# A change to a kernel

A Trainium2 kernel in raw Bass. Each change is traced through the code before it is run; then its result is given, and at the end why.

## The inputs

From the reference program:

~~~python
D_MODEL = 1024
BATCH = 1
SEQ = 256
DEPTH = 1
DEC_BATCH = 8
DEC_SEQ = 8
PAST_LEN = 2048
PAGE_SIZE = 128
D_MIX = D_MODEL
CONV_W = D_MIX // 2
CONV_GROUPS = 8
CONV_K = 3
LRU_W = D_MIX - CONV_W
LRU_HEADS = 8
LRU_HEAD_DIM = LRU_W // LRU_HEADS
LRU_CONV_K = 4
LRU_C = 8.0
N_EXPERTS = 32
TOP_K = 4
D_FF = D_MODEL
SWIGLU_LIMIT = 7.0
SWIGLU_ALPHA = 1.702
MOE_BLOCK = 128
LN_EPS = 1e-5
RMS_EPS = 1e-6
DEEPNORM_ALPHA = (2.0 * DEPTH) ** 0.25
DEEPNORM_BETA = (8.0 * DEPTH) ** -0.25
IN_COLS = 3 * CONV_W + 2 * LRU_W
kernel_name = "hybrid_conv_rglru_moe_decoder_step"
~~~

The reference program's inputs, by name, type and shape:

~~~text
x_prompt: float32 [1, 256, 1024]
x_sample: float32 [8, 8, 1024]
state_conv_a: float32 [1, 8, 2, 512]
state_conv_b: float32 [1, 8, 3, 512]
state_lru_h: float32 [1, 8, 512]
w_in: float32 [1, 1024, 2560]
conv_a_w: float32 [1, 3, 512]
conv_b_w: float32 [1, 4, 512]
conv_b_b: float32 [1, 512]
lru_wa: float32 [1, 8, 64, 64]
lru_ba: float32 [1, 512]
lru_wi: float32 [1, 8, 64, 64]
lru_bi: float32 [1, 512]
lru_lambda: float32 [1, 512]
gn_a: float32 [1, 512]
gn_b: float32 [1, 512]
w_out: float32 [1, 1024, 1024]
ln1_g: float32 [1, 1024]
ln1_b: float32 [1, 1024]
router_w: float32 [1, 1024, 32]
router_b: float32 [1, 32]
exp_w_gate: float32 [1, 32, 1024, 1024]
exp_b_gate: float32 [1, 32, 1024]
exp_w_up: float32 [1, 32, 1024, 1024]
exp_b_up: float32 [1, 32, 1024]
exp_w_down: float32 [1, 32, 1024, 1024]
exp_b_down: float32 [1, 32, 1024]
ln2_g: float32 [1, 1024]
ln2_b: float32 [1, 1024]
~~~

## The kernel

This version passes the check below. Parts that the changes do not touch are left out, as marked.

~~~python
import math
from contextlib import ExitStack
import concourse.bass as bass
from concourse import mybir
P = 128
D = 1024
CH = D // P
SEQ = 256
NB, DS = 8, 8
T = SEQ + NB * DS
TILES = [(0, 128), (128, 128), (256, 64)]
CW = 512
CT = CW // P
HIST = 3
SEG = HIST + DS
S0 = HIST + SEQ
FW = S0 + NB * SEG
OW = FW - HIST
NE, TOPK = 32, 4
UT = 64
MAXU = NE + T * TOPK // UT
TABW = MAXU + 2
HALF = D // 2
SLOTW = 4 * D
NSLOT = 6
ALPHA = 2.0 ** 0.25
LIMIT, SWISH = 7.0, 1.702
LN_EPS, RMS_EPS = 1e-5, 1e-6
LRU_C = 8.0
GELU_A, GELU_B = 0.044715, math.sqrt(2.0 / math.pi)
ROW_WA, ROW_WB, ROW_CB, ROW_BA, ROW_BI, ROW_LAM, ROW_GA, ROW_GB = 0, 3, 7, 8, 9, 10, 11, 12
ROW_SA, ROW_SB, ROW_H0, ROWS = 13, 29, 53, 61
OUT_PA, OUT_PB, OUT_PH, OUT_SA, OUT_SB, OUT_SH, OUTS = 0, 2, 5, 6, 22, 46, 54
IN_GROUPS = [(3, 3), (4, 4), (2, 5), (0, 3), (1, 4)]
LRU_BANKS = [(4, 5), (6, 1), (0, 0)]
CONV_BANKS = [(2, 3), (4, 5), (0, 0)]
LOGIT_BANKS = [1, 7, 3]
SUM_BANKS = [(5, 6), (7, 4), (2, 2)]
SUM_ORDER = (0, 1, 2)
PRIOR = [0, 0, 0, 3, 2, 2]
FIRST_BANKS = (4, 5, 6, 7)
NORM_ORDER = (0, 2, 1)
def hybrid_layer(nc, a):
    fp32, bf16 = mybir.dt.float32, mybir.dt.bfloat16
    i32, u32 = mybir.dt.int32, mybir.dt.uint32
    ALU, ACT, AX = mybir.AluOpType, mybir.ActivationFunctionType, mybir.AxisListType
    with ExitStack() as ctx:
        def sb(name, shape, dt=fp32):
            return ctx.enter_context(nc.sbuf_tensor(name, shape, dt))
        def sem(name):
            return ctx.enter_context(nc.semaphore(name))
# ... lines 52 to 80 left out
        AREA = 15600
        area = sb("area", [P, AREA])
        at = [0]
        def carve(parts, *dims):
            n = math.prod(dims)
            v = area[0:parts, at[0]:at[0] + n]
            at[0] += n
            assert at[0] <= AREA, at[0]
            return v if len(dims) == 1 else v.rearrange("p (a b) -> p a b", b=dims[1])
        xl_pad = carve(P, CT, FW)
        cv_pad = carve(P, CT, FW)
# ... lines 92 to 150 left out
        bank = [ctx.enter_context(nc.psum_tensor(f"bank{i}", [P, 512], fp32)) for i in range(8)]
        S = {n: sem(n) for n in (
# ... lines 153 to 159 left out
            "x1t_psum x1t_act part_psum part_ok logit_psum top_ok exp_ok chosen_ok rank_psum "
            "expert_col_ok expert_psum tab_ok bias_in bias_split gu_bias_used down_bias_in gates_T_psum gates_T_ok "
            "hi_ok low_zero parts_ok "
            "sel_ok "
            "gate_done gate_free up_done up_free sig_done glu_ok hid_ok "
            "member_ok gathered rows_ok xu_psum xu_ok hu_psum hu_ok y_done y_ok "
            "gated_ok spread_psum spread_ok combined total_ok "
            "ln2_centred ln2_var ln2_rstd ln2_norm out_dma dve_step act_step pool_step").split()}
        slot_loaded = [sem(f"slot_loaded{i}") for i in range(NSLOT)]
# ... lines 169 to 177 left out
        def slot_src(s, e):
            m = experts[s // 2]
            rows = m[e, (s % 2) * HALF:(s % 2 + 1) * HALF, :] if isinstance(e, int) else \
                m[bass.ds(e, 1), (s % 2) * HALF:(s % 2 + 1) * HALF, :].rearrange("o k n -> (o k) n")
            return rows.rearrange("(p c) n -> p (c n)", p=P)
        def slot(s):
            return ring[:, s, :].rearrange("p (c n) -> p c n", n=D)
        def sample_cols(v_, j):
            w_ = v_[:, j, S0:OW]
            return bass.AP(tensor=w_.tensor, offset=w_.offset, ap=[w_.ap[0], (SEG, NB), (1, DS)])
        @block.sync
        def _(sp):
            for t, (t0, n) in enumerate(TILES):
                src = a["x_prompt"][0, t0:t0 + n, :] if t < 2 else a["x_sample"].rearrange("b s d -> (b s) d")
                sp.dma_start(x[0:n, t, :], src).then_inc(x_in[t], 16)
            for i, (g, s) in enumerate(IN_GROUPS[:3]):
                group = ring[:, s, :].rearrange("p (c n) -> p c n", n=CW)
                if i == 0:
                    for c in range(CH):
                        sp.dma_start(group[:, c, :], w_in_v[:, c, g * CW:(g + 1) * CW])\
                            .then_inc(first_rows[c] if c < CH - 1 else slot_loaded[s], 16)
                    continue
                if i == 1:
# ... lines 201 to 240 left out
            def expert_load(e, before):
                used = sp.value_load(units_through[0:1, before], min_val=1, max_val=MAXU)
                for s in range(NSLOT):
                    sp.wait_ge(half_used[s // 2] if s % 2 == 0 else S[product_done[s // 2]], used)
                    sp.dma_start(ring[:, s, :], slot_src(s, e)).then_inc(slot_loaded[s], 16)
            expert_load(1, slice(0, 1))
            with sp.Fori(2, NE) as e:
                expert_load(e, bass.ds(e - 1, 1))
            for t in (1, 0, 2):
                t0, n = TILES[t]
                sp.wait_ge(ln2_ok[t], 1)
                dst = a["y_prompt"][0, t0:t0 + n, :] if t < 2 else a["y_sample"].rearrange("b s d -> (b s) d")
                sp.dma_start(dst, total[0:n, t, :]).then_inc(S["out_dma"], 16)
            sp.wait_ge(S["out_dma"], 48)
            sp.wait_ge(S["states_dma"], 96)
        @block.gpsimd
        def _(pool):
            g = nc.gpsimd
            step = [0]
            def settle(ins):
                step[0] += 1
                ins.then_inc(S["pool_step"], 1)
                pool.wait_ge(S["pool_step"], step[0])
# ... lines 264 to 274 left out
            g.tensor_copy(iota_s[:, :], iota_i[:, 0:UT]).then_inc(S["consts_ok"], 1)
            g.tensor_scalar(unit_steps[:, :], iota_i[:, 1:T // UT], UT, None, ALU.mult).then_inc(S["consts_ok"], 1)
            pool.wait_ge(S["consts_ok"], 5)
            settle(g.iota(iota_i[:, 0:TABW], pattern=[[UT, TABW]], base=1, channel_multiplier=0))
# ... lines 279 to 291 left out
            def put(col, n, src):
                return g.tensor_copy(states[:, :, col:col + n], src)
            def put_samples(j, col, n, src, first_col):
                return g.tensor_copy(
                    states[:, j, col:col + n * NB].rearrange("p (b k) -> p b k", k=n),
                    src.rearrange("p (b s) -> p b s", s=SEG)[:, :, first_col:first_col + n])
# ... lines 298 to 319 left out
        def _(act):
            s_ = nc.scalar
            step = [0]
            def settle(ins):
                step[0] += 1
                ins.then_inc(S["act_step"], 1)
                act.wait_ge(S["act_step"], step[0])
# ... lines 327 to 336 left out
            for t in range(3):
                act.wait_ge(S["xt_psum"], t + 1)
                if t < 2:
                    s_.copy(xT[:, 4:8, t * P:(t + 1) * P], bank[2 * t + 1][:, :].rearrange("p (c n) -> p c n", c=4))\
                        .then_inc(S["xt_act"], 1)
                else:
                    s_.copy(xT[:, 4:8, 2 * P:T], bank[5][:, 0:256].rearrange("p (c n) -> p c n", c=4))\
                        .then_inc(S["xt_act"], 1)
# ... lines 345 to 356 left out
            def gate_sigmoids(j):
                act.wait_ge(S["gates_psum"], j + 1)
                s_.activation(decay[:, j, :], bank[4][:, 0:OW], ACT.Sigmoid, bias=chan[:, j, ROW_BA:ROW_BA + 1])
                s_.activation(drive[:, j, :], bank[5][:, 0:OW], ACT.Sigmoid, bias=chan[:, j, ROW_BI:ROW_BI + 1])\
                    .then_inc(S["sig_ok"], 1)
# ... lines 362 to 395 left out
            def send_states():
                    act.wait_ge(S["states_psum"], 1)
                    s_.copy(states_out, bank[6][0:OUTS, :]).then_inc(S["states_sb"], 1)
                    act.wait_ge(S["states_sb"], 1)
                    for name, col, n in (("prompt_conv_a", OUT_PA, 2), ("prompt_conv_b", OUT_PB, 3),
                                         ("prompt_lru_h", OUT_PH, 1),
                                         ("sample_conv_a", OUT_SA, 16), ("sample_conv_b", OUT_SB, 24),
                                         ("sample_lru_h", OUT_SH, 8)):
                        dst = a[name][0]
                        if "conv" in name:
                            dst = dst.rearrange("b k c -> (b k) c")
                        act.dma_start(dst, states_out[col:col + n, :]).then_inc(S["states_dma"], 16)
            def x1t(t):
                act.wait_ge(S["x1t_psum"], NORM_ORDER.index(t) + 1)
                if t < 2:
                    for h_ in range(2):
                        last = s_.copy(xT[:, 4 * h_:4 * h_ + 4, t * P:(t + 1) * P],
                                       bank[((2, 3), (4, 5))[t][h_]][:, :].rearrange("p (c n) -> p c n", c=4))
                else:
                    last = s_.copy(xT[:, :, 2 * P:T], bank[0][:, :].rearrange("p (c n) -> p c n", c=CH))
                last.then_inc(S["x1t_act"], 1)
            def logit_parts(t):
                n = TILES[t][1]
                act.wait_ge(S["part_psum"], NORM_ORDER.index(t) + 1)
                if t < 2:
                    s_.copy(logit_part[:, t, :], bank[LOGIT_BANKS[t]][:, 0:n]).then_inc(S["part_ok"], 1)
                else:
                    s_.copy(logit_part[:, t, :].rearrange("p (a n) -> p a n", n=UT),
                            bank[LOGIT_BANKS[t]][:, 0:UT].unsqueeze(1).to_broadcast([P, 2, UT]))\
                        .then_inc(S["part_ok"], 1)
# ... lines 426 to 454 left out
            act.wait_ge(S["gates_T_psum"], 1)
            s_.copy(gates_T, bank[5][0:NE, 0:T]).then_inc(S["gates_T_ok"], 1)
            act.wait_ge(S["tab_ok"], 1)
            n_unit = act.value_load(units_through[0:1, NE - 1:NE], min_val=NE, max_val=MAXU)
            with act.Fori(0, n_unit) as u:
# ... lines 460 to 465 left out
                act.wait_ge(S["spread_psum"], u + 1)
                s_.copy(spread, bank[5][:, 0:T]).then_inc(S["spread_ok"], 1)
                act.wait_ge(S["xu_psum"], u + 2)
                s_.copy(xTu, bank[3][:, :]).then_inc(S["xu_ok"], 1)
                act.wait_ge(S["y_done"], u + 1)
                s_.copy(y_rows, bank[2][:, :]).then_inc(S["y_ok"], 1)
            for t, (t0, n) in enumerate(TILES):
                act.wait_ge(S["ln2_var"], t + 1)
# ... lines 474 to 479 left out
        def _(dve):
            v = nc.vector
            step = [0]
            def settle(ins):
                step[0] += 1
                ins.then_inc(S["dve_step"], 1)
                dve.wait_ge(S["dve_step"], step[0])
# ... lines 487 to 495 left out
            for t in range(3):
                dve.wait_ge(S["xt_psum"], t + 1)
                if t < 2:
                    v.tensor_copy(xT[:, 0:4, t * P:(t + 1) * P], bank[2 * t][:, :].rearrange("p (c n) -> p c n", c=4))\
                        .then_inc(S["xt_dve"], 1)
                else:
                    v.tensor_copy(xT[:, 0:4, 2 * P:T], bank[4][:, 0:256].rearrange("p (c n) -> p c n", c=4))\
                        .then_inc(S["xt_dve"], 1)
# ... lines 504 to 510 left out
            dve.wait_ge(S["lam_exp"], 1)
            v.tensor_scalar(w, q, 1.0, None, ALU.add).then_inc(S["lam_w"], 1)
            dve.wait_ge(S["lam_w"], 1)
            settle(v.tensor_scalar(d, w, -1.0, None, ALU.add))
            settle(v.tensor_scalar(rec, d, 1e-30, None, ALU.max))
            settle(v.reciprocal(rec, rec))
            settle(v.tensor_tensor(rec, rec, q, ALU.mult))
            settle(v.tensor_scalar(extra, d, 0.0, None, ALU.is_equal))
            settle(v.tensor_tensor(extra, extra, q, ALU.mult))
            dve.wait_ge(S["lam_ln"], 1)
# ... lines 521 to 523 left out
            settle(v.tensor_tensor(res, res, extra, ALU.add))
            v.tensor_scalar(lam8[:, 0, :], res, -LRU_C, None, ALU.mult)
            v.tensor_scalar(lam8[:, 1, :], res, LRU_C, None, ALU.mult).then_inc(S["lam_ok"], 1)
            dve.wait_ge(S["hist_ok"], CT)
            dve.wait_ge(S["pads_ok"], 1)
# ... lines 529 to 553 left out
            def masked_v(j):
                dve.wait_ge(S["proj_done"], 3 * CT + j + 1)
                v.tensor_tensor(cv_pad[:, j, HIST:S0], bank[j][:, 0:SEQ], gate_c[:, j, 0:SEQ], ALU.mult)\
                    .then_inc(S["cv_ok"], 1)
                v.tensor_tensor(cv_pad[:, j, S0:FW].rearrange("p (b s) -> p b s", s=SEG)[:, :, HIST:SEG],
                                bank[j][:, SEQ:T].rearrange("p (b s) -> p b s", s=DS),
                                gate_c[:, j, SEQ:T].rearrange("p (b s) -> p b s", s=DS), ALU.mult)\
                    .then_inc(S["cv_ok"], 1)
# ... lines 562 to 590 left out
            def conv_a_tile(j):
                dve.wait_ge(S["cv_ok"], 2 * (j + 1))
                settle(v.tensor_scalar(conv_a[:, j, :], cv_pad[:, j, 1:1 + OW], chan[:, j, ROW_WA:ROW_WA + 1],
                                       None, ALU.mult))
                for k in range(1, 3):
                    last = v.scalar_tensor_tensor(conv_a[:, j, :], cv_pad[:, j, 1 + k:1 + k + OW],
                                                  chan[:, j, ROW_WA + k:ROW_WA + k + 1], conv_a[:, j, :],
                                                  ALU.mult, ALU.add)
                    if k == 1:
                        settle(last)
                last.then_inc(S["conv_ok"], 1)
            def gated_a(j):
                dve.wait_ge(S["proj_done"], 4 * CT + j + 1)
                dve.wait_ge(S["gained_ok"], j + 1)
                for dst, conv, s in ((mixT[:, j, :], conv_gained, "bank_dve"),
                                     (plain_a[:, j, 0:T], conv_a, "plain_ok")):
                    v.tensor_tensor(dst[:, 0:SEQ], bank[j][:, 0:SEQ], conv[:, j, 0:SEQ], ALU.mult)
                    v.tensor_tensor(dst[:, SEQ:T].rearrange("p (b s) -> p b s", s=DS),
                                    bank[j][:, SEQ:T].rearrange("p (b s) -> p b s", s=DS), sample_cols(conv, j),
                                    ALU.mult).then_inc(S[s], 1)
            masked_v(2)
            masked_v(3)
            for j in range(CT):
                conv_a_tile(j)
            def inv_rms_in(col, s):
                for n, c0, c1 in ((P, col, col + 2), (UT, col + 2, col + 3)):
                    last = v.tensor_scalar(rms[0:n, c0:c1], bank[7][0:n, c0:c1], 1.0 / CW, RMS_EPS, ALU.mult, ALU.add)
                settle(last)
                v.reciprocal(rms[:, col:col + 2], rms[:, col:col + 2])
                v.reciprocal(rms[0:UT, col + 2:col + 3], rms[0:UT, col + 2:col + 3]).then_inc(S[s], 1)
            gated_a(0)
            gated_a(1)
            dve.wait_ge(S["rmsb_psum"], 1)
            inv_rms_in(0, "rmsb_in")
            gated_a(2)
            gated_a(3)
            dve.wait_ge(S["squared"], 1)
            v.reduce_sum(sq_sum[:, 1, :], sq.rearrange("p c t -> p t c"), AX.X).then_inc(S["sqa_ok"], 1)
            def add_product(t, banks, col, s):
                n = TILES[t][1]
                for h_ in range(2):
                    src = banks[h_][0:n, :] if t < 2 else banks[h_][UT * h_:UT * h_ + UT, :]
                    last = v.scalar_tensor_tensor(x[0:n, t, h_ * 512:(h_ + 1) * 512], src,
                                                  rms[0:n, col + t:col + t + 1],
                                                  x[0:n, t, h_ * 512:(h_ + 1) * 512], ALU.mult, ALU.add)
                last.then_inc(S[s], 1)
            dve.wait_ge(S["rmsb_ok"], 1)
            dve.wait_ge(S["x_scaled"], 1)
            for t in range(3):
                dve.wait_ge(S["lru_psum"], t + 1)
                add_product(t, [bank[i] for i in LRU_BANKS[t]], 0, "lru_left")
                if t == 0:
                    dve.wait_ge(S["rmsa_psum"], 1)
                    inv_rms_in(3, "rmsa_in")
            dve.wait_ge(S["rmsa_ok"], 1)
            def moments(src, t, n, s):
                v.bn_stats(stats[0:n, t, 0:6], src[0:n, t, 0:512])
                settle(v.bn_stats(stats[0:n, t, 6:12], src[0:n, t, 512:1024]))
                settle(v.bn_aggr(mean_var[0:n, t, :], stats[0:n, t, :].rearrange("p (a b) -> p a b", b=6)))
                settle(v.tensor_scalar(rstd[0:n, t:t + 1], mean_var[0:n, t, 1:2], LN_EPS, None, ALU.add))
                v.reciprocal(rstd[0:n, t:t + 1], rstd[0:n, t:t + 1]).then_inc(S[s], 1)
            def offset(t):
                v.scalar_tensor_tensor(shift[:, t:t + 1], mean_var[:, t, 0:1], -1.0, rstd[:, t:t + 1],
                                       ALU.mult, ALU.mult).then_inc(S["shift_ok"], 1)
            def affine(dst, t, n, centred, count, root, s, order):
                v.scalar_tensor_tensor(dst[0:n, t, :], dst[0:n, t, :], mean_var[0:n, t, 0:1], ln_g[0:n, :],
                                       ALU.subtract, ALU.mult).then_inc(S[centred], 1)
                dve.wait_ge(S[centred], count)
                dve.wait_ge(S[root], order.index(t) + 1)
                v.scalar_tensor_tensor(dst[0:n, t, :], dst[0:n, t, :], rstd[0:n, t:t + 1], ln_b[0:n, :],
                                       ALU.mult, ALU.add).then_inc(s, 1)
            dve.wait_ge(S["ln1_in"], 32)
            def residual(t):
                n, i = TILES[t][1], NORM_ORDER.index(t)
                dve.wait_ge(S["out_psum"], i + 1)
                dve.wait_ge(S["lru_left"], 3)
                add_product(t, [bank[i] for i in CONV_BANKS[t]], 3, "resid_ok")
                dve.wait_ge(S["resid_ok"], i + 1)
                moments(x, t, n, "var_ok")
            def best_experts(t):
                n = P
                dve.wait_ge(S["logit_psum"], NORM_ORDER.index(t) + 1)
                settle(v.tensor_tensor(logits[0:n, t, :], bank[LOGIT_BANKS[t]][0:n, 0:NE], router_b[0:n, :], ALU.add))
                settle(v.max(top_v[0:n, t, :], logits[0:n, t, :]))
                v.tensor_scalar(gsum[0:n, t:t + 1], top_v[0:n, t, 0:1], -1.0, None, ALU.mult).then_inc(S["top_ok"], 1)
                settle(v.max_index(top_i[0:n, t, :].bitcast(u32), top_v[0:n, t, :], logits[0:n, t, :]))
                settle(v.tensor_copy(top_f[0:n, t, :], top_i[0:n, t, 0:TOPK].bitcast(u32)))
                hot = onehot[0:n, t, :].rearrange("p (k e) -> p k e", e=NE)
                settle(v.tensor_tensor(hot, iota_e[0:n, :].unsqueeze(1).to_broadcast([n, TOPK, NE]),
                                       top_f[0:n, t, :].unsqueeze(2).to_broadcast([n, TOPK, NE]), ALU.is_equal))
                settle(v.reduce_sum(chosen_f[0:n, t, :], hot.rearrange("p k e -> p e k"), AX.X))
                v.tensor_copy(chosen[0:n, t, :], chosen_f[0:n, t, :]).then_inc(S["chosen_ok"], 1)
            def normed_gates(t):
                n = P
                dve.wait_ge(S["exp_ok"], NORM_ORDER.index(t) + 1)
                settle(v.reciprocal(gsum[0:n, 3 + t:4 + t], gsum[0:n, 3 + t:4 + t]))
                settle(v.tensor_scalar(gates[0:n, t, :], gates[0:n, t, :], gsum[0:n, 3 + t:4 + t], None, ALU.mult))
            residual(0)
            dve.wait_ge(S["states_ok"], 1)
            settle(v.memset(ends[:, 0:1], 0.0))
            dve.wait_ge(S["rstd_ok"], 1)
            offset(0)
            for i, t in enumerate(NORM_ORDER[1:]):
                residual(t)
                affine(x, t, TILES[t][1], "centred_ok", i + 1, "rstd_ok", x1_ok[t], NORM_ORDER)
            dve.wait_ge(S["router_in"], 32)
            for t in NORM_ORDER:
                best_experts(t)
            def members(dst, where, u):
                for t in range(3):
                    last = v.tensor_scalar(dst[:, t, :], iota_s[:, :], unit_base[:, u], where(t),
                                           ALU.add, ALU.is_equal)
                last.then_inc(S["member_ok"], 1)
            dve.wait_ge(S["rank_psum"], 1)
            rank = bank[6][:, 0:3 * NE].rearrange("p (t e) -> p t e", e=NE)
            settle(v.scalar_tensor_tensor(first_place[:, :], rank[:, :, 0], 1.0, chosen_f[:, :, 0], ALU.add, ALU.mult))
            members(first_member, lambda t: first_place[:, t:t + 1], slice(0, 1))
            counts = bank[6][:, 3 * NE:4 * NE]
            settle(v.tensor_tensor(more, counts.unsqueeze(2).to_broadcast([P, NE, T // UT - 1]),
                                   unit_steps[:, :].unsqueeze(1).to_broadcast([P, NE, T // UT - 1]), ALU.is_gt))
            settle(v.reduce_sum(n_more, more, AX.X))
            settle(v.tensor_tensor_scan(ends[:, 1:NE + 1], n_more, ones[:, 0:NE], 0.0, ALU.add, ALU.add))
            v.tensor_copy(units_through[:, :], ends[0:1, 1:NE + 1])
            v.tensor_scalar(last_unit[:, :], ends[0:1, NE:NE + 1], -1.0, None, ALU.add)
            v.tensor_scalar(ended, ends[:, 1:NE + 1], part_1[:, 0:1], None, ALU.is_lt)
            settle(v.scalar_tensor_tensor(pos, ends[:, 0:NE].unsqueeze(1).to_broadcast([P, 3, NE]), float(UT),
                                          rank, ALU.mult, ALU.add))
            v.reduce_sum(expert_col, ended, AX.X).then_inc(S["expert_col_ok"], 1)
            settle(v.scalar_tensor_tensor(place, pos, 1.0, chosen_f, ALU.add, ALU.mult))
            def gated_members(src, e):
                for t in range(3):
                    last = v.tensor_scalar(gated[:, t, :].rearrange("p (h s) -> p h s", h=2),
                                           src[:, t, :].unsqueeze(1).to_broadcast([P, 2, UT]),
                                           gate_of[:, t, e], None, ALU.mult)
                last.then_inc(S["gated_ok"], 1)
            for t in range(3):
                normed_gates(t)
            picks = picked.rearrange("p t (k e) -> p t k e", e=NE)
            settle(v.tensor_tensor(picks, onehot.rearrange("p t (k e) -> p t k e", e=NE),
                                   gates.unsqueeze(3).to_broadcast([P, 3, TOPK, NE]), ALU.mult))
            settle(v.reduce_sum(gate_of, picks.rearrange("p t k e -> p t e k"), AX.X))
            dve.wait_ge(S["member_ok"], 1)
            gated_members(first_member, slice(0, 1))
            dve.wait_ge(S["expert_psum"], 1)
            v.tensor_scalar(unit_expert[:, :], bank[7][0:1, 0:TABW], float(NE - 1), None, ALU.min)\
                .then_inc(S["tab_ok"], 1)
            dve.wait_ge(S["tab_ok"], 1)
            dve.wait_ge(S["scaled_ok"], 3)
            dve.sem_inc(S["gate_free"], 1)
            dve.wait_ge(S["gathered"], 1)
            v.memset(x_parts[UT:P, 7, :], 0.0).then_inc(S["low_zero"], 1)
            for t in range(2):
                dve.wait_ge(S["hi_ok"], t + 1)
                settle(v.tensor_tensor(x[:, t, :], x[:, t, :], x_parts[:, 3 * t, :], ALU.subtract))
                settle(v.tensor_copy(x_parts[:, 3 * t + 1, :], x[:, t, :]))
                v.tensor_tensor(x_parts[:, 3 * t + 2, :], x[:, t, :], x_parts[:, 3 * t + 1, :], ALU.subtract)\
                    .then_inc(S["parts_ok"], 1)
            dve.wait_ge(S["hi_ok"], 3)
            settle(v.tensor_tensor(x[0:UT, 2, :], x[0:UT, 2, :], x_parts[0:UT, 6, :], ALU.subtract))
            settle(v.tensor_copy(x_parts[0:UT, 7, :], x[0:UT, 2, :]))
            settle(v.tensor_copy(x_parts[UT:P, 6, :], x_parts[0:UT, 7, :]))
            v.tensor_tensor(x_parts[0:UT, 7, :], x[0:UT, 2, :], x_parts[0:UT, 7, :], ALU.subtract)\
                .then_inc(S["parts_ok"], 1)
            n_last = dve.value_load(last_unit[0:1, 0:1], min_val=NE - 1, max_val=MAXU - 1)
            def add_results(u, order, then=None):
                for i, t in enumerate(order):
                    n = TILES[t][1]
                    dve.wait_ge(S["combined"], u * 3 + (i + 1))
                    for h_ in range(2):
                        b = bank[SUM_BANKS[t][h_]]
                        src = b[0:n, :] if t < 2 else b[UT * h_:UT * h_ + UT, :]
                        cols = slice(h_ * HALF, (h_ + 1) * HALF)
                        last = v.tensor_tensor(total[0:n, t, cols], src, total[0:n, t, cols], ALU.add)
                    last.then_inc(S["total_ok"], 1)
                    if then:
                        dve.wait_ge(S["total_ok"], u * 3 + (i + 1))
                        then(t)
            def unit(u, next_expert, next_unit):
                dve.wait_ge(S["gate_done"], u + 1)
                v.tensor_scalar(g_min, bank[0][:, :], LIMIT, None, ALU.min).then_inc(S["gate_free"], 1)
                dve.wait_ge(S["gated_ok"], u + 1)
                members(member, lambda t: place[:, t, next_expert], next_unit)
                dve.wait_ge(S["sig_done"], u + 1)
                v.tensor_tensor(g_min, g_min, sig, ALU.mult).then_inc(S["glu_ok"], 1)
                dve.wait_ge(S["up_done"], u + 1)
                v.tensor_scalar(up_clip, bank[1][:, :], LIMIT, -LIMIT, ALU.min, ALU.max).then_inc(S["up_free"], 1)
                dve.wait_ge(S["up_free"], u + 1)
                dve.wait_ge(S["glu_ok"], u + 1)
                v.scalar_tensor_tensor(hid, up_clip, 1.0, g_min, ALU.add, ALU.mult).then_inc(S["hid_ok"], 1)
                dve.wait_ge(S["gu_bias_used"], u + 1)
                v.tensor_copy(bias_sel[:, :], four_ident[0:3 * NE, next_expert].to_broadcast([3 * NE, UT]))\
                    .then_inc(S["sel_ok"], 1)
                dve.wait_ge(S["spread_psum"], u + 1)
                dve.wait_ge(S["member_ok"], u + 2)
                gated_members(member, next_expert)
            add_results(0, SUM_ORDER)
            second = dve.value_load(unit_expert[0:1, 1:2], min_val=0, max_val=NE - 1)
            unit(0, bass.ds(second, 1), slice(1, 2))
            with dve.Fori(0, n_last) as before:
                e = dve.value_load(unit_expert[0:1, bass.ds(before + 2, 1)], min_val=0, max_val=NE - 1)
                add_results(before + 1, SUM_ORDER)
                unit(before + 1, bass.ds(e, 1), bass.ds(before + 2, 1))
            dve.wait_ge(S["ln2_in"], 32)
            def second_norm(t):
                moments(total, t, TILES[t][1], "ln2_var")
                if t == 0:
                    dve.wait_ge(S["ln2_rstd"], 1)
                    offset(0)
                else:
                    affine(total, t, TILES[t][1], "ln2_centred", t, "ln2_rstd", ln2_ok[t], (0, 1, 2))
            add_results(n_last + 1, (0, 1, 2), then=second_norm)
        @block.tensor
        def _(pe):
            mm = nc.tensor.matmul
            pe.wait_ge(S["ident_ok"], 1)
            for t, (t0, n) in enumerate(TILES):
                pe.wait_ge(x_in[t], 16)
                for c in range(CH):
                    b, col = 2 * t + c // 4, (c % 4) * n
                    last = nc.tensor.transpose(bank[b][:, col:col + n], x[0:n, t, c * P:(c + 1) * P],
                                               ident[0:n, 0:n])
                last.then_inc(S["xt_psum"], 1)
            pe.wait_ge(S["xt_dve"], 3)
            pe.wait_ge(S["xt_act"], 3)
            def by_channel():
                pe.wait_ge(S["params_in"], 16 * 11)
                for j in range(CT):
                    last = nc.tensor.transpose(bank[3][:, j * 64:j * 64 + ROWS], params[:, j * P:(j + 1) * P],
                                               ident[0:ROWS, 0:ROWS])
                last.then_inc(S["chan_psum"], 1)
            def gate_products(j):
                pe.wait_ge(S["xc_ok"], j + 1)
                if j:
                    pe.wait_ge(S["sig_ok"], j)
                mm(bank[4][:, 0:OW], wa_bd[:, j, :], xc[:, j, :], start=True, stop=True)
                mm(bank[5][:, 0:OW], wi_bd[:, j, :], xc[:, j, :], start=True, stop=True)\
                    .then_inc(S["gates_psum"], 1)
            def sum_squares(col, ok, s):
                pe.wait_ge(S[ok], 1)
                for t, (t0, n) in enumerate(TILES):
                    last = mm(bank[7][0:n, col + t:col + t + 1], sq_sum[:, col // 3, t0:t0 + n], ones[:, 0:1],
                              start=True, stop=True)
                last.then_inc(S[s], 1)
            seen = [0] * NSLOT
            first_slot = IN_GROUPS[0][1]
            seen[first_slot] = 1
            w = ring[:, first_slot, :].rearrange("p (c n) -> p c n", n=CW)
            for c in range(CH):
                pe.wait_ge(first_rows[c] if c < CH - 1 else slot_loaded[first_slot], 16)
                for j in range(CT):
                    last = mm(bank[FIRST_BANKS[j]][:, 0:T], w[:, c, j * P:(j + 1) * P], xT[:, c, :],
                              start=c == 0, stop=c == CH - 1)
                    if c == CH - 1:
                        last.then_inc(S["proj_done"], 1)
                if c == 3:
                    by_channel()
            freed = {2: ("gl_ok", 1), 3: ("c_ok", 1), 4: ("cv_ok", 2)}
            for gi, (g, s) in enumerate(IN_GROUPS):
                if gi == 0:
                    continue
                seen[s] += 1
                w = ring[:, s, :].rearrange("p (c n) -> p c n", n=CW)
                for j in range(CT):
                    if j == 0:
                        pe.wait_ge(slot_loaded[s], 16 * seen[s])
                    if gi == 1 and j == 3:
                        pe.wait_ge(S["chan_ok"], 1)
                    if gi > 1:
                        name, per = freed[gi]
                        pe.wait_ge(S[name], per * (j + 1))
                    for c in range(CH):
                        last = mm(bank[j][:, 0:T], w[:, c, j * P:(j + 1) * P], xT[:, c, :],
                                  start=c == 0, stop=c == CH - 1)
                    last.then_inc(S["proj_done"], 1)
                    if gi == 2:
                        if j == 0:
                            pe.wait_ge(S["gatew_in"], 64)
                        gate_products(j)
                    if gi == 4 and j == 1:
                        pe.wait_ge(S["consts_ok"], 6)
                        sum_squares(0, "sqb_ok", "rmsb_psum")
            def out_product(t, banks, grp, s):
                t0, n = TILES[t]
                sides = [(h_, c) for h_ in range(2) for c in range(CT)] if t < 2 else \
                    [(h_, c) for c in range(CT) for h_ in range(2)]
                for h_, c in sides:
                    out = bank[banks[h_]][0:n, :] if t < 2 else bank[banks[h_]][UT * h_:UT * h_ + UT, :]
                    last = mm(out, mixT[:, grp * CT + c, t0:t0 + n], slot(s)[:, c, h_ * 512:(h_ + 1) * 512],
                              start=c == 0, stop=c == CT - 1, skip_group_check=t == 2)
                return last
            pe.wait_ge(S["yb_ok"], 1)
            pe.wait_ge(slot_loaded[5], 32)
            pe.wait_ge(S["sig_ok"], CT)
            for t in range(3):
                if t:
                    pe.wait_ge(S["bank_dve"], CT)
                    pe.wait_ge(S["plain_ok"], CT)
                if t == 1:
                    sum_squares(3, "sqa_ok", "rmsa_psum")
                out_product(t, LRU_BANKS[t], 1, 5).then_inc(S["lru_psum"], 1)
            pe.wait_ge(slot_loaded[3], 48)
            for i, t in enumerate(NORM_ORDER):
                if i:
                    pe.wait_ge(S["lru_left"], 3)
                out_product(t, CONV_BANKS[t], 0, 3).then_inc(S["out_psum"], 1)
            def states_rows():
                pe.wait_ge(S["states_ok"], 1)
                for j in range(CT):
                    last = nc.tensor.transpose(bank[6][0:OUTS, j * P:(j + 1) * P], states[:, j, 0:OUTS],
                                               ident[:, :])
                last.then_inc(S["states_psum"], 1)
            pe.wait_ge(S["router_in"], 32)
            pe.wait_ge(S["four_ok"], 1)
            def x1t(t):
                t0, n = TILES[t]
                pe.wait_ge(x1_ok[t], 1)
                for c in range(CH):
                    b, col = ((2, 4)[t] + c // 4, (c % 4) * P) if t < 2 else (0, c * n)
                    last = nc.tensor.transpose(bank[b][:, col:col + n], x[0:n, t, c * P:(c + 1) * P],
                                               ident[0:n, 0:n])
                last.then_inc(S["x1t_psum"], 1)
            def router(t):
                t0, n = TILES[t]
                pe.wait_ge(S["x1t_act"], NORM_ORDER.index(t) + 1)
                for c in range(CH):
                    j = c % 4
                    last = mm(bank[LOGIT_BANKS[t]][j * NE:(j + 1) * NE, 0:n], router_w[:, c, :], xT[:, c, t0:t0 + n],
                              start=c < 4, stop=c >= 4, tile_position=(0, j * NE), skip_group_check=True)
                last.then_inc(S["part_psum"], 1)
            def logit_sum(t):
                pe.wait_ge(S["part_ok"], NORM_ORDER.index(t) + 1)
                mm(bank[LOGIT_BANKS[t]][:, 0:NE], logit_part[:, t, :], four_ident[:, :], start=True, stop=True)\
                    .then_inc(S["logit_psum"], 1)
            first, second, third = NORM_ORDER
            x1t(first)
            router(first)
            x1t(second)
            logit_sum(first)
            router(second)
            logit_sum(second)
            states_rows()
            x1t(third)
            router(third)
            logit_sum(third)
            pe.wait_ge(S["states_sb"], 1)
            pe.wait_ge(S["chosen_ok"], 3)
            for t, (t0, n) in enumerate(TILES):
                for t2 in range(t):
                    mm(bank[6][:, t * NE:(t + 1) * NE], ones_bf[:, :], chosen[:, t2, :],
                       start=t2 == 0, stop=False)
                before_it = earlier_bf[:, :] if t < 2 else earlier_twice[:, :, :].rearrange("p a n -> p (a n)")
                mm(bank[6][:, t * NE:(t + 1) * NE], before_it, chosen[0:n, t, :],
                   start=t == 0, stop=True)
            for t, (t0, n) in enumerate(TILES):
                last = mm(bank[6][:, 3 * NE:4 * NE], ones_bf[0:n, :], chosen[0:n, t, :],
                          start=t == 0, stop=t == 2)
            last.then_inc(S["rank_psum"], 1)
            def gather():
                for k in range(8):
                    for side in range(2):
                        last = mm(bank[3][side * UT:(side + 1) * UT, :], member[:, k // 3, :],
                                  x_parts[:, k, side * HALF:(side + 1) * HALF], start=k == 0, stop=k == 7,
                                  skip_group_check=True)
                last.then_inc(S["gathered"], 1)
            def first_gather():
                for t, (t0, n) in enumerate(TILES):
                    for side in range(2):
                        last = mm(bank[3][side * UT:(side + 1) * UT, :], first_member[0:n, t, :],
                                  x[0:n, t, side * HALF:(side + 1) * HALF], start=t == 0, stop=t == 2,
                                  skip_group_check=True)
                last.then_inc(S["gathered"], 1)
            def transposed(b, src, s):
                for c in range(4):
                    last = nc.tensor.transpose(bank[b][:, c * P:(c + 1) * P],
                                               src.rearrange("p (k c) -> p c k", c=4)[:, c, :], ident[:, :])
                last.then_inc(S[s], 1)
            pe.wait_ge(S["member_ok"], 1)
            first_gather()
            pe.wait_ge(S["expert_col_ok"], 1)
            mm(bank[7][0:1, 0:TABW], expert_col[0:TABW, :], ident[0:TABW, 0:TABW], start=True, stop=True)\
                .then_inc(S["expert_psum"], 1)
            pe.wait_ge(S["rows_ok"], 1)
            transposed(3, x_rows, "xu_psum")
            pe.wait_ge(S["gated_ok"], 1)
            for t, (t0, n) in enumerate(TILES):
                last = nc.tensor.transpose(bank[5][0:NE, t0:t0 + n], gate_of[0:n, t, :], ident[0:n, 0:n])
            last.then_inc(S["gates_T_psum"], 1)
            pe.wait_ge(S["tab_ok"], 1)
            n_last = pe.value_load(last_unit[0:1, 0:1], min_val=NE - 1, max_val=MAXU - 1)
            def product(b, m, left, s, e, between=None):
                for hf in range(2):
                    pe.wait_ge(slot_loaded[2 * m + hf], e * 16 + 16 * (PRIOR[2 * m + hf] + 1))
                    w = slot(2 * m + hf)
                    for c in range(4):
                        lhsT = left[:, c * P + hf * UT:c * P + hf * UT + UT]
                        end = hf == 1 and c == 3
                        for side in range(2):
                            last = mm(bank[b][side * UT:(side + 1) * UT, :], lhsT,
                                      w[:, c, side * HALF:(side + 1) * HALF],
                                      start=m == 2 and hf == 0 and c == 0, stop=end, skip_group_check=True)
                    if hf == 0:
                        last.then_inc(half_used[m], 1)
                        if between:
                            between()
                last.then_inc(S[s], 1)
            def biased(b, m):
                for side in range(2):
                    last = mm(bank[b][side * UT:(side + 1) * UT, :], bias_sel[:, :],
                              bias_parts[:, m, side * HALF:(side + 1) * HALF], start=True, stop=False, skip_group_check=True)
                return last
            def gated_biases():
                pe.wait_ge(S["down_bias_in"], 16)
                pe.wait_ge(S["gates_T_ok"], 1)
                for t in SUM_ORDER:
                    t0, n = TILES[t]
                    for h_ in range(2):
                        b = bank[SUM_BANKS[t][h_]]
                        last = mm(b[0:n, :] if t < 2 else b[UT * h_:UT * h_ + UT, :], gates_T[:, t0:t0 + n],
                                  down_bias[:, 2 * h_:2 * h_ + 2, :], start=True, stop=True, skip_group_check=True)
                    last.then_inc(S["combined"], 1)
            def combine(u, order):
                pe.wait_ge(S["spread_ok"], u + 1)
                pe.wait_ge(S["y_ok"], u + 1)
                for t in order:
                    t0, n = TILES[t]
                    for h_ in range(2):
                        b = bank[SUM_BANKS[t][h_]]
                        last = mm(b[0:n, :] if t < 2 else b[UT * h_:UT * h_ + UT, :],
                                  spread[UT * h_:UT * h_ + UT, t0:t0 + n], y_rows[UT * h_:UT * h_ + UT, :],
                                  start=True, stop=True, skip_group_check=True)
                    last.then_inc(S["combined"], 1)
            def unit(u, e, results):
                pe.wait_ge(S["xu_ok"], u + 1)
                pe.wait_ge(S["sel_ok"], u + 1)
                pe.wait_ge(S["gate_free"], u + 1)
                biased(0, 0)
                product(0, 0, xTu, "gate_done", e, between=results)
                biased(1, 1).then_inc(S["gu_bias_used"], 1)
                product(1, 1, xTu, "up_done", e)
                pe.wait_ge(S["parts_ok"], 3)
                pe.wait_ge(S["low_zero"], 1)
                pe.wait_ge(S["member_ok"], u + 2)
                gather()
                pe.wait_ge(S["total_ok"], u * 3 + 3)
                pe.wait_ge(S["gated_ok"], u + 1)
                for t, (t0, n) in enumerate(TILES):
                    last = nc.tensor.transpose(bank[5][:, t0:t0 + n], gated[0:n, t, :], ident[0:n, 0:n])
                last.then_inc(S["spread_psum"], 1)
                pe.wait_ge(S["hid_ok"], u + 1)
                transposed(4, hid, "hu_psum")
                pe.wait_ge(S["rows_ok"], u + 2)
                transposed(3, x_rows, "xu_psum")
                pe.wait_ge(S["hu_ok"], u + 1)
                product(2, 2, hTu, "y_done", e)
            pe.wait_ge(S["bias_split"], 1)
            unit(0, 0, gated_biases)
            with pe.Fori(0, n_last) as before:
                e = pe.value_load(unit_expert[0:1, bass.ds(before + 1, 1)], min_val=0, max_val=NE - 1)
                unit(before + 1, e, lambda: combine(before, SUM_ORDER))
            combine(n_last, (0, 1, 2))
_INS = ["x_prompt", "x_sample", "state_conv_a", "state_conv_b", "state_lru_h", "w_in", "conv_a_w", "conv_b_w",
        "conv_b_b", "lru_wa", "lru_ba", "lru_wi", "lru_bi", "lru_lambda", "gn_a", "gn_b", "w_out", "ln1_g", "ln1_b",
        "router_w", "router_b", "exp_w_gate", "exp_b_gate", "exp_w_up", "exp_b_up", "exp_w_down", "exp_b_down",
        "ln2_g", "ln2_b"]
_OUTS = [("y_prompt", (1, SEQ, D)), ("y_sample", (NB, DS, D)), ("prompt_conv_a", (1, 1, 2, CW)),
         ("prompt_conv_b", (1, 1, 3, CW)), ("prompt_lru_h", (1, 1, CW)), ("sample_conv_a", (1, NB, 2, CW)),
         ("sample_conv_b", (1, NB, 3, CW)), ("sample_lru_h", (1, NB, CW))]
def kernel(**inputs):
    import numpy as np
    import concourse.bacc as bacc
    from concourse.bass_utils import run_bass_kernel_spmd
    nc = bacc.Bacc("TRN2", target_bir_lowering=False, num_devices=1)
    arrays, args = {}, {}
    for name in _INS:
        v = np.ascontiguousarray(inputs[name])
        arrays[f"in_{name}"] = v
        args[name] = nc.dram_tensor(f"in_{name}", v.shape, mybir.dt.from_np(v.dtype), kind="ExternalInput").ap()
    for name, shape in _OUTS:
        args[name] = nc.dram_tensor(f"out_{name}", shape, mybir.dt.float32, kind="ExternalOutput").ap()
    hybrid_layer(nc, args)
    r = run_bass_kernel_spmd(nc, [arrays], core_ids=[0])
    return tuple(r.results[0][f"out_{name}"] for name, _ in _OUTS)
~~~

## The check

Each version is built for the chip and then run in the instruction-level simulator with its race detector on. The run must end, and the outputs must be finite and agree with the reference within bounds. A version can fail by a data race, a semaphore race, a deadlock, NaN or inf, wrong values, a read of memory that it has not written, or a refusal by the build. The simulator fills memory that was never written with NaN and refuses most reads of bytes that still belong to an earlier tile. The race detector takes semaphore waits and drains, with what follows from them, as order. Queue order serves between TensorE's matmuls and transposes, except in the row-tile case below; on another engine it does not order a compute instruction's write after an earlier compute instruction's read, whatever the distance. It also counts as data races, when nothing orders them, two engines on one PSUM bank and 32-partition quadrant, reads included; two matmuls from different row tiles of one tiling mode into one bank and quadrant; and two Pool instructions in which different Q7 cores both read or both write the same 16 partitions, the cores being counted from each operand's start partition. A wait on an engine's compute instruction covers its earlier compute instructions. Most reads of SBUF or PSUM bytes last written under another tensor's name are refused, padding included.

## Change 1, to the kernel above

~~~diff
--- before.py
+++ after.py
@@ -783,9 +783,9 @@
                 dve.wait_ge(S["spread_psum"], u + 1)
                 dve.wait_ge(S["member_ok"], u + 2)
                 gated_members(member, next_expert)
-            add_results(0, SUM_ORDER)
             second = dve.value_load(unit_expert[0:1, 1:2], min_val=0, max_val=NE - 1)
             unit(0, bass.ds(second, 1), slice(1, 2))
+            add_results(0, SUM_ORDER)
             with dve.Fori(0, n_last) as before:
                 e = dve.value_load(unit_expert[0:1, bass.ds(before + 2, 1)], min_val=0, max_val=NE - 1)
                 add_results(before + 1, SUM_ORDER)
@@ -1001,8 +1001,11 @@
             def gated_biases():
                 pe.wait_ge(S["down_bias_in"], 16)
                 pe.wait_ge(S["gates_T_ok"], 1)
+                pe.wait_ge(S["spread_ok"], 1)
                 for t in SUM_ORDER:
                     t0, n = TILES[t]
+                    if t == 2:
+                        pe.wait_ge(S["y_ok"], 1)
                     for h_ in range(2):
                         b = bank[SUM_BANKS[t][h_]]
                         last = mm(b[0:n, :] if t < 2 else b[UT * h_:UT * h_ + UT, :], gates_T[:, t0:t0 + n],
@@ -1011,6 +1014,7 @@
             def combine(u, order):
                 pe.wait_ge(S["spread_ok"], u + 1)
                 pe.wait_ge(S["y_ok"], u + 1)
+                pe.wait_ge(S["total_ok"], u * 3 + 3)
                 for t in order:
                     t0, n = TILES[t]
                     for h_ in range(2):
@@ -1031,7 +1035,10 @@
                 pe.wait_ge(S["low_zero"], 1)
                 pe.wait_ge(S["member_ok"], u + 2)
                 gather()
-                pe.wait_ge(S["total_ok"], u * 3 + 3)
+                if results:
+                    pe.wait_ge(S["total_ok"], u * 3 + 3)
+                else:
+                    pe.wait_ge(S["gates_T_ok"], 1)
                 pe.wait_ge(S["gated_ok"], u + 1)
                 for t, (t0, n) in enumerate(TILES):
                     last = nc.tensor.transpose(bank[5][:, t0:t0 + n], gated[0:n, t, :], ident[0:n, 0:n])
@@ -1043,7 +1050,8 @@
                 pe.wait_ge(S["hu_ok"], u + 1)
                 product(2, 2, hTu, "y_done", e)
             pe.wait_ge(S["bias_split"], 1)
-            unit(0, 0, gated_biases)
+            unit(0, 0, None)
+            gated_biases()
             with pe.Fori(0, n_last) as before:
                 e = pe.value_load(unit_expert[0:1, bass.ds(before + 1, 1)], min_val=0, max_val=NE - 1)
                 unit(before + 1, e, lambda: combine(before, SUM_ORDER))
~~~

### Trace

1. Hunks in order.
- DVE: `add_results(0, SUM_ORDER)` moves behind `unit(0, ...)`. It touches `combined`, `total_ok`, `total` and banks 5, 6, 7, 4, 2.
- PE `gated_biases`: new waits `spread_ok` 1 and, before t=2, `y_ok` 1.
- PE `combine`: new wait `total_ok >= u*3+3`.
- PE `unit`: with no `results`, the `total_ok` wait becomes `gates_T_ok` 1 (bank 5).
- PE: `unit(0, 0, None)`, then `gated_biases()`, before the Fori.

2. Does DVE `unit(0)` now hang without bias sums? It waits `gate_done` 1, `gated_ok` 1, `sig_done` 1, `up_done` 1, `up_free` 1, `glu_ok` 1, `gu_bias_used` 1, `spread_psum` 1 and `member_ok` 2. PE `unit(0)` gives its share before needing any `combined` or `total_ok`: `gates_T_ok` 1 comes from ACT ahead of its Fori, and `gated_ok` 1 from `first_member`. PE's `hid_ok` 1 comes from DVE mid-unit, before DVE waits `spread_psum`, which PE has already raised. No cycle.

3. Can `gated_biases` hang at `y_ok` 1? ACT's trip u=0 waits `spread_psum` 1, `xu_psum` 2, `y_done` 1; PE raises all three inside `unit(0)`. Lines 460 to 465 of that loop are left out; the printed PE waits `rows_ok` 2 and `hu_ok` 1 need what they supply, and neither depends on sums in printed code. The waits are met.

4. Bank 5. `unit(0)` transposes `gated` into it. Its previous reader is ACT's `s_.copy(gates_T, bank[5][0:NE, 0:T])`, finished at `gates_T_ok` 1, now awaited. ACT reads it to `spread`; `spread_ok` 1 precedes the bias matmul. DVE reads it next, and `combine(0)` waits `total_ok` 3. Unit 1 transposes only after `total_ok` 6. Closed in both directions.

5. Banks 6, 7, 4.
- Bank 6: DVE's last rank read is `pos`, settled before `expert_col_ok`, which PE awaited.
- Bank 7: `unit_expert` is read before `tab_ok`, awaited.
- Bank 4: `hid` transposes; their copy ends at `hu_ok` 1, awaited before `product(2, ...)`, so before the biases. The earlier bank 4 reader, ACT's `x1t`, ended before `router(1)`.

6. Bank 2. `product(2, 2, hTu, "y_done", 0)` starts with `start=True`, since `m == 2`. ACT copies it to `y_rows`; `y_ok` 1 guards the t=2 biases. Those write partitions 0-63 and 64-127, different quadrants, both with start, so no flag clears the other half. DVE reads, then `total_ok` 3, then `combine(0)`, then `total_ok` 6 before product 2 of unit 1.

7. Row tiles: `gates_T` has 32 rows, all at row 0; `combine` uses rows 0-63 and 64-127. Within one `combine`, half 0 goes to banks 5, 7 and lower 2, half 1 to 6, 4 and upper 2. Different row tiles never share a bank and quadrant there, and DVE's `total_ok` separates biases from `combine(0)`.

8. Counts. Biases raise `combined` to 3. Trip 0: `combine(0)` needs `spread_ok` 1, `y_ok` 1, `total_ok` 3 and gives 6; DVE `add_results(1)` waits 4, 5, 6 and gives `total_ok` 6; PE unit 1 waits `1*3+3` = 6. Middle trip before=15: `combine(15)` needs 48, unit 16 needs 51, which `add_results(16)` gives. Trip before=n_last-1: unit n_last waits 3*n_last+3. Then `combine(n_last)` needs the same value, reached in DVE's last trip, and raises `combined` to 3*n_last+6, which `add_results(n_last+1)` waits for.

9. DVE now runs `add_results(0)` directly followed by `add_results(1)`, both in place on `total`. The Trainium skill says the DRAIN after every DVE op does not make a same-engine read after write safe. Is there a wait? `add_results(1)` needs `combined` 4, raised by `combine(0)`, which waits `total_ok` 3, raised by the last writes of `add_results(0)`. PE carries the order; the added line in `combine` supplies it. Later pairs also have it.

10. Lost order for DVE `unit(0)`: formerly it followed `combined` 1-3; now its first wait is `gate_done` 1, a later PE point than everything that formerly stood before the biases. `dve.value_load(unit_expert...)` still follows `tab_ok` and `scaled_ok` 3, so `total` is initialised.

11. Buffers living longer: `gates_T` and `down_bias` are read after unit 0's ACT and DVE writes. Their placement is in left-out lines; no printed line writes them in a unit. `spread` and `y_rows` are rewritten in trip 1 only after `combine(0)`, through `spread_psum` 2 and `y_done` 2.

12. Each semaphore still has its one incrementing side, and the new waits are monotone. Riskiest is `total` in step 9, closed by `pe.wait_ge(S["total_ok"], u * 3 + 3)` in `combine`. The remaining doubt is an unseen alias of `gates_T` or `down_bias`. The forecast is a pass.

Verdict before the run: it passes the check (chance of passing: 87 in 100).

### Result

The version passed the check. It also gave the right result on a Trainium2 chip.

## Why change 1 passed

A near version failed with a data race:

~~~text
PsumBankConflict: PSUM bank conflict (core 0): PE WRITE(bank5) and the earlier DVE READ(bank5) both use PSUM bank 5, partitions 0-31, and nothing orders them: the earlier instruction is DVE instruction #223 and engine PE is only synchronized with DVE instructions through #219.
Prior Instruction I-906 : DVE TensorTensor wait:S[combined]>=1 out=[dt.float32@area_set:[[15600, 128], [1, 512]]] in=[dt.float32@bank5_set:[[512, 128], [1, 512]], dt.float32@area_set:[[15600, 128], [1, 512]]] op=AluOpType.add 
[cut]
~~~

From that version to this one:

~~~diff
--- before.py
+++ after.py
@@ -1015,4 +1015,5 @@
                 pe.wait_ge(S["spread_ok"], u + 1)
                 pe.wait_ge(S["y_ok"], u + 1)
+                pe.wait_ge(S["total_ok"], u * 3 + 3)
                 for t in order:
                     t0, n = TILES[t]
~~~

The weak point is bank 5 between the bias sums and `combine(0)`. DVE's `add_results(0, SUM_ORDER)` now runs after `unit(0, ...)`, so its read of bank 5 comes late. PE goes straight from `gated_biases()` into trip 0, where `combine(0)` first writes bank 5 again (`SUM_BANKS[0]` is `(5, 6)`).

In the kernel before the change, `unit(0)` itself waited `total_ok` 3 before its bank 5 transposes. That wait is now skipped for lack of `results`, and the added `pe.wait_ge(S["total_ok"], u * 3 + 3)` in `combine` replaces it. For u of 1 or more, `unit(u)` has already waited the same value, so the line bites at u = 0.

The near version lacks only that line. Its message names a DVE add on bank 5 with `wait:S[combined]>=1`, which is the t=0, first-half add of `add_results(0)`. The PE write is likely `combine(0)`'s first matmul; the printed message does not identify it.

The rule stands in the message and the check, and the PSUM page of the Trainium skill agrees: two engines on one bank and quadrant must be ordered. This version also gave the right result on a chip; the near version on a chip is not run.

The trace in hindsight. Step 4 decided it: it traced bank 5 and closed DVE's read with "`combine(0)` waits `total_ok` 3", exactly the line the near version lacks. Steps 9 and 12 put the main risk on `total`, held by the same line; the message shows bank 5 reported first. The counts 48, 51 and 3*n_last+6 recount correctly. 

Steps 3 and 5 rested on left-out ACT lines (`rows_ok`, `hu_ok`), step 7 on the unseen placement of `gates_T`, and step 11 on the unseen placement of `gates_T` and `down_bias`. The pass settles those doubts as far as the check covers them, and the chip run gave right values.

To carry over. When a first group of PSUM sums moves later and a `total_ok` wait is dropped from that first pass, check that the next TensorE write to each of those banks still waits for VectorE's reads, first trip included.
